# A change to a kernel

A Trainium2 kernel in raw Bass. Each change is traced through the code before it is run; then its result is given, and at the end why.

## The inputs

From the reference program:

~~~python
D_MODEL = 1024
BATCH = 1
SEQ = 256
DEPTH = 2
MEM_LEN = 256
EPS = 1e-6
N_Q_HEADS = 16
N_KV_HEADS = 2
HEAD_DIM = 64
WINDOW = 128
BLOCK = 128
N_BUCKETS = 32
MAX_DISTANCE = 128
N_X_HEADS = 4
X_HEAD_DIM = 256
EXPAND = 2
D_INNER = EXPAND * D_MODEL
SSM_HEAD_DIM = 64
N_SSM_HEADS = D_INNER // SSM_HEAD_DIM
N_SSM_GROUPS = 4
HEADS_PER_GROUP = N_SSM_HEADS // N_SSM_GROUPS
D_STATE = 128
CONV_WIDTH = 4
CHUNK = 128
DT_MIN = 1e-3
DT_MAX = 1e-1
D_FF = 2816
N_EXPERTS = 8
TOP_K = 2
Q_W = N_Q_HEADS * HEAD_DIM
KV_W = N_KV_HEADS * HEAD_DIM
XQ_W = N_X_HEADS * X_HEAD_DIM
SWA_IN_W = Q_W + 2 * KV_W + XQ_W
SWA_CAT_W = Q_W + XQ_W
BC_W = N_SSM_GROUPS * D_STATE
CONV_CH = D_INNER + 2 * BC_W
SSM_IN_W = D_INNER + CONV_CH + N_SSM_HEADS + XQ_W
SSM_CAT_W = D_INNER + XQ_W
N_EVEN = (DEPTH + 1) // 2
N_ODD = DEPTH // 2
kernel_name = 'hybrid_swa_ssd_moe_memory_trunk'
~~~

The reference program's inputs, by name, type and shape:

~~~text
x: float32 [1, 256, 1024]
mem: float32 [1, 256, 1024]
g_mix: float32 [2, 1024]
g_ffn: float32 [2, 1024]
g_mem: float32 [2, 1024]
w_mem_kv: float32 [2, 1024, 2048]
rel_bias: float32 [32, 16]
swa_w_in: float32 [1, 1024, 2304]
swa_sinks: float32 [1, 16]
swa_w_out: float32 [1, 2048, 1024]
ssm_w_in: float32 [1, 1024, 6176]
ssm_conv_w: float32 [1, 4, 3072]
ssm_conv_b: float32 [1, 3072]
ssm_dt_bias: float32 [1, 32]
ssm_A_log: float32 [1, 32]
ssm_D: float32 [1, 32]
ssm_g_norm: float32 [1, 2048]
ssm_w_out: float32 [1, 3072, 1024]
ffn_w_gate: float32 [1, 1024, 2816]
ffn_w_up: float32 [1, 1024, 2816]
ffn_w_down: float32 [1, 2816, 1024]
moe_w_router: float32 [1, 1024, 8]
moe_w_gate: float32 [1, 8, 1024, 2816]
moe_w_up: float32 [1, 8, 1024, 2816]
moe_w_down: float32 [1, 8, 2816, 1024]
g_final: float32 [1024]
~~~

## The kernel

This version passes the check below. Parts that the changes do not touch are left out, as marked.

~~~python
import math
from contextlib import ExitStack
import numpy as np
import concourse.bass as bass
from concourse import mybir
F32 = mybir.dt.float32
F32R = mybir.dt.float32r
I32 = mybir.dt.int32
ALU = mybir.AluOpType
ACT = mybir.ActivationFunctionType
AX_X = mybir.AxisListType.X
P = 128
D = 1024
KD = D // P
NT = 2
S = NT * P
EPS = 1e-6
NEG = -1e30
HQ, HD = 16, 64
NB, MAX_DIST = 32, 128
HX, XD = 4, 256
DI = 2048
KI = DI // P
NH = 32
G, HPG, PH = 4, 8, 64
KBC = 8
CW = 4
FF = 2816
NE = 8
FC = FF // 256
PC_MIX, PC_FFN, PC_MEM = 0, 16, 32
PC_CW = 48
PC_CB = PC_CW + 24 * CW
PC_GN = PC_CB + 24
PC_RT = PC_GN + KI
PC_N = PC_RT + KD * NE
PR_SINK, PR_DTB, PR_ALOG, PR_D, PR_N = 0, 16, 48, 80, 112
C_ID, C_TRI, C_SU, C_J, C_ONE, C_IO, C_ST, C_LT, C_E, C_K, C_N = 0, 128, 256, 384, 512, 640, 768, 896, 960, 968, 992
RING = 3
HIS, LOS = 3, 2
AHEAD = 3
GATHER_BANK = (7, 0, 1, 7)
FCJ = 6
UJ = 33
SLOTS = P
OVER = 3
UNIT = 2048
# ... lines 48 to 69 left out
def weight_units(a):
    def cols(w, c0, n):
        return w.rearrange("(t p) n -> p t n", p=P)[:, :, c0:c0 + n]
    def kb(w, kg, n):
        return w.rearrange("(t p) n -> p t n", p=P)[:, 4 * kg:4 * kg + 4, 512 * n:512 * n + 512]
    units = []
    for layer in range(2):
        if layer == 1:
            units += [(kb(a["swa_w_out"][0], kg, n), "b") for n in range(2) for kg in range(4)]
        mk = a["w_mem_kv"][layer]
        units += [(cols(mk, 256 * j, 256), "a") for j in range(4)]
        units += [(kb(mk, kg, 2 + n), "b") for n in range(2) for kg in range(2)]
        if layer == 0:
            units += [(cols(a["swa_w_in"][0], 256 * j, 256), "a") for j in range(9)]
    ffn = [None] * (3 * FC)
    for c in range(FC):
        ffn[ffn_at(c, 0)] = (cols(a["ffn_w_gate"][0], 256 * c, 256), "a")
        ffn[ffn_at(c, 1)] = (cols(a["ffn_w_up"][0], 256 * c, 256), "a")
        ffn[ffn_at(c, 2)] = (a["ffn_w_down"][0].rearrange("(t p) n -> p t n", p=P)[:, 2 * c:2 * c + 2, :], "d")
    units += ffn
    w = a["ssm_w_in"][0]
    units += [(cols(w, DI + 3072 + NH + 256 * j, 256), "a") for j in range(4)]
    units += [(cols(w, DI + 3072, NH), "t")]
    units += [(cols(w, 2 * DI + 256 * j, 256), "a") for j in range(4)]
    units += [(cols(w, DI + 256 * j, 256), "a") for j in range(8)]
    units += [(kb(w, kg, n), "b") for n in range(4) for kg in range(2)]
    units += [(kb(a["ssm_w_out"][0], kg, n), "b") for n in range(2) for kg in range(6)]
    return units
def ffn_at(c, part):
    if part == 2:
        return 3 * c + 4 if c < FC - 1 else 3 * FC - 1
    return max(3 * c - 1, 0) + part
def job_unit(c, part):
    gate = 0 if c == 0 else 4 + 6 * (c - 1)
    if part == 2:
        return UJ - 1 if c == FCJ - 1 else 30 if c == FCJ - 2 else 8 + 6 * c
    return gate + part * (1 if c == FCJ - 1 else 2)
def trunk(nc, a, out):
    units = weight_units(a)
    OUT0, KV1, FFN0, L1, MOE = 17, 25, 33, 33 + 3 * FC, len(units)
    ctx = ExitStack()
    with ctx:
        def sb(name, shape, dtype=F32, stack=ctx):
            return stack.enter_context(nc.sbuf_tensor(name, shape, dtype))
        def sem(name):
            return ctx.enter_context(nc.semaphore(name))
        ring = sb("ring", [P, RING, UNIT])
        whi = sb("whi", [P, HIS, UNIT], F32R)
        wlo = sb("wlo", [P, LOS, UNIT], F32R)
        x = sb("x", [P, NT, D])
        hT_hi, hT_lo = sb("hT_hi", [P, KD, S], F32R), sb("hT_lo", [P, KD, S], F32R)
# ... lines 121 to 126 left out
            xqT = sb("xqT", [P, KD, S], F32, early)
        with ExitStack() as late:
            y = sb("y", [P, NT, DI], F32, late)
            st = sb("st", [P, G, 512], F32, late)
        sb("pair_a", [P, 6 * D])
        with ExitStack() as early:
            mem = sb("mem", [P, NT, D], F32, early)
        with ExitStack() as late:
            prob = sb("prob", [P, 2, 2, S], F32, late)
            probT = sb("probT", [P, 2, 2 * S], F32, late)
        with ExitStack() as end:
            gfin = sb("gfin", [P, D], F32, end)
        sb("pair_b", [P, 2 * D])
        with ExitStack() as l0:
            xn = sb("xn", [P, NT, D], F32, l0)
        with ExitStack() as l0:
            qT = sb("qT", [P, KD, S], F32, l0)
        with ExitStack() as l1:
            BCT = sb("BCT", [P, KBC, S], F32, l1)
# ... lines 146 to 171 left out
            jobcomb = sb("jobcomb", [P, NT, 1 + NE + OVER], F32, moe)
            overe, jobs = sb("overe", [P, OVER], F32, moe), sb("jobs", [P, 1], F32, moe)
            overe_i, jobs_i = sb("overe_i", [P, OVER], I32, moe), sb("jobs_i", [P, 1], I32, moe)
        sb("pair_e", [P, 2600 + 6 * NT * NH + 2 * P + 512])
        Lm = actf[:, :, :].rearrange("p a (h t) -> p a h t", h=4)
        dec = nt[:, :, :].rearrange("p a (h t) -> p a h t", h=4)
        con = sb("con", [P, C_N])
# ... lines 179 to 190 left out
        brow_dram = nc.dram_tensor("brow_dram", (HQ, 384), F32, kind="Internal").ap()
# ... lines 192 to 198 left out
        selT = cat_hi[:, 21, :].rearrange("p (t s) -> p t s", t=NT)
        memT1_hi, memT1_lo = cat_hi[:, 16:24, :], cat_lo[:, 16:24, :]
        hankel = [c[:, 16:24, :] for c in (cat_hi, cat_lo)]
        hTf = y[:, 0, :].rearrange("p (k s) -> p k s", k=KD)
        grow = y[:, 1, 0:D]
        PB = [ctx.enter_context(nc.psum_tensor(f"PB{i}", [P, 512], F32)) for i in range(8)]
        names = """x_in mem_in par_in rel_in brow_set brow_st hank_in stores units_used mhalf_set nsink_set bias_full brow_done
            kz_zero sq_done var_done rstd_done xn_done tr_full tr_drained s_full mx_done nm_done sd_done exp_done es_done
# ... lines 207 to 211 left out
            yd_full yo_full yo_done yy_done yg_done rt_chain rt_exp final""".split()
        q = {n: sem(n) for n in names}
        raw_in = [sem(f"raw_in{i}") for i in range(RING)]
        drained = [sem(f"drained{i}") for i in range(4)]
        ident = con[:, C_ID:C_ID + P]
        tri = con[:, C_TRI:C_TRI + P]
        su = con[:, C_SU:C_SU + P]
        antiJ = con[:, C_J:C_J + P]
        block = ctx.enter_context(nc.Block())
        def unit_view(n, kind):
            r = ring[:, n % RING, :]
            if kind == "a":
                return r.rearrange("p (k c) -> p k c", k=8)
            if kind == "b":
                return r.rearrange("p (k c) -> p k c", k=4)
            if kind == "d":
                return r.rearrange("p (k c) -> p k c", k=2)
            return r[:, 0:8 * NH].rearrange("p (k c) -> p k c", k=8)
        def parts(n, kind, moe=False):
            k = {"a": 8, "b": 4, "d": 2, "t": 8}[kind]
            w = 8 * NH if kind == "t" else UNIT
            lo = wlo[:, n % LOS, 0:w] if not moe else (hT_lo[:, :, :].rearrange("p k s -> p (k s)") if n % 3 == 2 else wlo[:, n % 3, :])
            return (whi[:, n % HIS, 0:w].rearrange("p (k c) -> p k c", k=k), lo.rearrange("p (k c) -> p k c", k=k))
        def width(n):
            return 8 * NH if n == L1 + 4 else UNIT
        def unit_landed(eng, n, job=0):
            eng.wait_ge(raw_in[n % RING], 16 * (n // RING + 1) + job * (16 * UJ // RING))
        R_MEM0, R_H0, R_MEM1, R_F0, R_H1, R_Y, R_F1, R_FIN = range(8)
        TR_BEFORE = {R_MEM0: 0, R_H0: 4, R_MEM1: 8, R_F0: 12, R_H1: 16, R_Y: 20, R_F1: 28}
        fills, last_unit = {}, []
        for name, start, n, per in (("k0", 0, 4, 1), ("v0", 4, 4, 2), ("q", 8, 4, 1), ("kv", 12, 1, 1), ("xq0", 13, 4, 1),
# ... lines 243 to 245 left out
            last_unit += [start + j if per == 1 else start + per * (j // NT) + per - 1 for j in range(n)]
        def fill_ready(eng, f):
            eng.wait_ge(q["units_used"], last_unit[f] + 1)
        def fills_drained(eng, name):
            end = fills[name] + {"out0": 4, "out1": 4, "xq0": 4, "xq1": 4, "v1": 4, "x": 8}[name]
            for f in range(end - 4, end):
                eng.wait_ge(drained[f % 4], f // 4 + 1)
        @block.sync
        def _(sp):
            sp.dma_start(mem[:, :, :], a["mem"][0].rearrange("(t p) d -> p t d", p=P)).then_inc(q["mem_in"], 16)
            sp.dma_start(pc[:, :], a["pcol"]).then_inc(q["par_in"], 16)
            sp.dma_start(con[:, :], a["const"]).then_inc(q["par_in"], 16)
            sp.dma_start(pr[:, :], a["prow"].partition_broadcast(P).rearrange("p a n -> p (a n)")).then_inc(q["par_in"], 16)
            sp.dma_start(x[:, :, :], a["x"][0].rearrange("(t p) d -> p t d", p=P)).then_inc(q["x_in"], 16)
            def load(n):
                if n >= RING:
                    sp.wait_ge(q["lo_ready"], n - RING + 1)
                src, kind = units[n]
                sp.dma_start(unit_view(n, kind), src).then_inc(raw_in[n % RING], 16)
            for n in range(RING):
                load(n)
            sp.dma_start(rel[:, :], a["rel_bias"]).then_inc(q["rel_in"], 16)
            sp.dma_start(buck[:, :], a["bucket"]).then_inc(q["rel_in"], 16)
            sp.wait_ge(q["brow_done"], 1)
            sp.dma_start(brow_dram, brow[:, :]).then_inc(q["brow_st"], 16)
            sp.wait_ge(q["brow_st"], 16)
            for half in range(2):
                sp.dma_start(hankel[half].bitcast(F32), bass.AP(brow_dram.tensor, 384 * 8 * half, [[1, P], [384, 8], [1, S]])).then_inc(q["hank_in"], 16)
            for n in range(RING, OUT0 + RING):
                load(n)
            sp.wait_ge(q["s_full"], 16)
            sp.dma_start(xn[:, :, :], a["mem"][0].rearrange("(t p) d -> p t d", p=P)).then_inc(q["mem_in"], 16)
            for n in range(OUT0 + RING, MOE):
                load(n)
            sp.wait_ge(q["tr_full"], 28)
            sp.dma_start(grow, a["g_ffn"][1:2, :].partition_broadcast(P).rearrange("p a n -> p (a n)")).then_inc(q["late_in"], 16)
            sp.dma_start(gfin[:, :], a["g_final"].partition_broadcast(P).rearrange("p a n -> p (a n)")).then_inc(q["late_in"], 16)
            def expert_loads(job, e):
                def w(name):
                    return a[name][0, bass.ds(e, 1)].rearrange("e (t p) n -> p (e t) n", p=P)
                srcs = [None] * UJ
                for part, name in enumerate(("moe_w_gate", "moe_w_up")):
                    for c in range(FCJ - 1):
                        for kg in range(2):
                            srcs[job_unit(c, part) + kg] = (w(name)[:, 4 * kg:4 * kg + 4, 512 * c:512 * c + 512], "b")
                    srcs[job_unit(FCJ - 1, part)] = (w(name)[:, :, 512 * (FCJ - 1):FF], "a")
                for c in range(FCJ - 1):
                    for n in range(2):
                        srcs[job_unit(c, 2) + n] = (w("moe_w_down")[:, 4 * c:4 * c + 4, 512 * n:512 * n + 512], "b")
                srcs[job_unit(FCJ - 1, 2)] = (w("moe_w_down")[:, 20:22, :], "d")
                for m, (src, kind) in enumerate(srcs):
                    n = MOE + m
                    sp.wait_ge(q["lo_ready"], n - RING + 1 + job * UJ)
                    sp.dma_start(unit_view(n, kind), src).then_inc(raw_in[n % RING], 16)
            with sp.Fori(0, NE) as e:
                expert_loads(e, e)
            sp.wait_ge(q["jobs_ready"], 1)
            last = sp.value_load(jobs_i[0:1, 0:1], min_val=NE - 1, max_val=NE - 1 + OVER)
            with sp.If(last > NE - 1):
                with sp.Fori(NE, last + 1) as job:
                    expert_loads(job, sp.value_load(overe_i[0:1, bass.ds(job - NE, 1)], min_val=0, max_val=NE - 1))
            sp.wait_ge(q["final"], 2)
            sp.dma_start(out[0].rearrange("(t p) d -> p t d", p=P), xn[:, :, :]).then_inc(q["stores"], 16)
            sp.wait_ge(q["stores"], 16)
        @block.gpsimd
        def _(pool):
            pool.memset(mhalf[:, :], -0.5).then_inc(q["mhalf_set"], 1)
            pool.memset(kz[:, :, :, :], 0.0).then_inc(q["kz_zero"], 1)
            pool.memset(vz[:, :, :, :], 0.0).then_inc(q["kz_zero"], 1)
            pool.wait_ge(q["mhalf_set"], 1)
            def rms(r, width):
                for t in range(NT):
                    c = 2 * r + t
                    pool.wait_ge(q["sq_done"], c + 1)
                    pool.tensor_scalar(var[:, c:c + 1], ssq[:, c:c + 1], 1.0 / width, EPS, ALU.mult, ALU.add).then_inc(q["var_done"], 1)
                    pool.wait_ge(q["var_done"], c + 1)
                    pool.tensor_tensor(rstd[:, c:c + 1], var[:, c:c + 1], mhalf[:, :], ALU.pow).then_inc(q["rstd_done"], 1)
            for r in (R_MEM0, R_H0, R_MEM1, R_F0, R_H1):
                rms(r, D)
            pool.wait_ge(q["dt_ready"], 1)
            pool.wait_ge(q["par_in"], 48)
            for s in range(2 * G):
                c, g = divmod(s, G)
                xs = y[:, c, 512 * g:512 * g + 512].rearrange("p (h d) -> p h d", h=HPG)
                for half in range(2):
                    h0 = HPG * g + 4 * half
                    n = 2 * s + half
                    if n >= 2:
                        pool.wait_ge(q["seg_full"], n - 1)
                    pool.tensor_tensor(Lm[:, n % 2], su.unsqueeze(1).to_broadcast([P, 4, P]),
                                       dta[:, c, h0:h0 + 4].unsqueeze(2).to_broadcast([P, 4, P]), ALU.mult).then_inc(q["l_ready"], 1)
                if s == 0:
                    pool.wait_ge(q["xs_ready"], 8)
                    pool.wait_ge(q["eac_done"], 2)
                if s >= 1:
                    pool.wait_ge(q["yd_full"], s)
                pool.tensor_tensor(xdt[:, :, :], xs, dt[:, c, HPG * g:HPG * g + HPG].unsqueeze(2).to_broadcast([P, HPG, PH]),
                                   ALU.mult).then_inc(q["xdt_ready"], 1)
                if c == 0:
                    pool.wait_ge(q["xdt_ready"], s + 1)
                    if s >= 1:
                        pool.wait_ge(q["st_full"], s)
                    pool.tensor_tensor(xde[:, :, :], xdt[:, :, :], toe[:, HPG * g:HPG * g + HPG].unsqueeze(2).to_broadcast([P, HPG, PH]),
                                       ALU.mult).then_inc(q["xde_ready"], 1)
                if s >= 1:
                    pool.wait_ge(q["yy_done"], s)
                pool.tensor_tensor(xsD[:, :, :], xs, pr[:, PR_D + HPG * g:PR_D + HPG * g + HPG].unsqueeze(2).to_broadcast([P, HPG, PH]),
                                   ALU.mult).then_inc(q["xsD_ready"], 1)
            rms(R_Y, DI)
            rms(R_F1, D)
            rms(R_FIN, D)
        @block.scalar
        def _(ac):
            split_next = [0]
            def split_hi(n, job=0, w=UNIT):
                unit_landed(ac, n, job)
                if n >= HIS:
                    ac.wait_ge(q["units_used"], n - HIS + 1 + job * UJ)
                nc.scalar.activation(whi[:, n % HIS, 0:w], ring[:, n % RING, 0:w], ACT.Copy).then_inc(q["hi_ready"], 1)
            def ahead(n):
                while split_next[0] <= n:
                    split_hi(split_next[0], 0, width(split_next[0]))
                    split_next[0] += 1
            def square_sum(r, src, dump):
                for t in range(NT):
                    if t or r:
                        ac.wait_ge(q["sq_done"], 2 * r + t)
                    nc.scalar.activation(dump, src[:, t, :], ACT.Square,
                                         accum_out=ssq[:, 2 * r + t:2 * r + t + 1]).then_inc(q["sq_done"], 1)
            def norm_hi(r, dst, nk):
                f = TR_BEFORE[r]
                for t in range(NT):
                    for k in range(0, nk, 4):
                        ac.wait_ge(q["tr_drained"], f + 1)
                        nc.scalar.activation(dst[:, k:k + 4, P * t:P * t + P], nt[:, f % 2, :].rearrange("p (k s) -> p k s", k=4),
                                             ACT.Copy).then_inc(q["t_hi"], 1)
                        f += 1
            def gemm_out(f, dst, scale=1.0, func=ACT.Copy):
                ahead(last_unit[f] + 2)
                fill_ready(ac, f)
# ... lines 386 to 522 left out
            for s in range(2 * G):
                c, g = divmod(s, G)
                for half in range(2):
# ... lines 526 to 530 left out
                    if c == 0 and half == 0:
                        ac.wait_ge(q["bt_full"], s + 1)
                        nc.scalar.activation(btok[:, :], PB[7][:, 256:384], ACT.Copy).then_inc(q["btok_done"], 1)
                if c == 0:
                    ac.wait_ge(q["st_full"], s + 1)
                    nc.scalar.activation(st[:, g, :], PB[6][:, :], ACT.Copy).then_inc(q["st_done"], 1)
            for i in range(8):
                if i >= 2:
# ... lines 539 to 544 left out
            ahead(last_unit[fills["out1"] + 3] + 2)
            fills_drained(ac, "out1")
            square_sum(R_F1, x, dump)
            ahead(MOE + AHEAD - 1)
            for t in range(NT):
                ac.wait_ge(q["hn_mul"], t + 1)
                nc.scalar.activation(hn_hi[:, t, :], xn[:, t, :], ACT.Copy).then_inc(q["hn_ready"], 1)
            ac.wait_ge(q["rt_chain"], 4)
            nc.scalar.activation(pe8[:, :, :], nv1[:, :, :], ACT.Exp).then_inc(q["rt_exp"], 1)
            def gather_out(job, i):
                ac.wait_ge(q["ga_full"], 4 * job + i + 1)
                dst = (xg_hi, xg_lo)[i // 2][:, 4 * (i % 2):4 * (i % 2) + 4, :]
                nc.scalar.activation(dst, PB[GATHER_BANK[i]][:, :].rearrange("p (k s) -> p k s", k=4), ACT.Copy).then_inc(q["ga_done"], 1)
            for i in range(4):
                gather_out(0, i)
            ac.wait_ge(q["jobs_ready"], 1)
            last_job = ac.value_load(jobs_i[0:1, 0:1], min_val=NE - 1, max_val=NE - 1 + OVER)
            def expert(job, last):
                done = [AHEAD]
                def ahead_job(m):
                    while done[0] <= min(m, UJ - 1 if last else UJ - 1 + AHEAD):
                        split_hi(MOE + done[0], job)
                        done[0] += 1
                def used(m):
                    ac.wait_ge(q["units_used"], MOE + m + 1 + job * UJ)
                def silu(c):
                    w = 512 if c < FCJ - 1 else 256
                    m = job_unit(c, 0) + (1 if c < FCJ - 1 else 0)
                    ahead_job(m + AHEAD)
                    used(m)
                    nc.scalar.activation(actf[:, c % 2, 0:w], PB[2 * (c % 2)][:, 0:w], ACT.Silu).then_inc(q["e_silu"], 1)
                def turn_hi(c):
                    nk = 4 if c < FCJ - 1 else 2
                    ac.wait_ge(q["e_t"], FCJ * job + c + 1)
                    nc.scalar.activation(aT_hi[:, c % 2, 0:nk, :], PB[4][:, 0:P * nk].rearrange("p (k s) -> p k s", k=nk), ACT.Copy).then_inc(q["e_thi"], 1)
                silu(0)
                silu(1)
                turn_hi(0)
                ahead_job(7 + AHEAD)
                ac.wait_ge(q["selT_full"], job + 1)
                nc.scalar.activation(selT, PB[7][:, 0:S].rearrange("p (t s) -> p t s", t=NT), ACT.Copy).then_inc(q["selT_done"], 1)
                for c in range(2, FCJ - 1):
                    silu(c)
                    turn_hi(c - 1)
                silu(FCJ - 1)
                turn_hi(FCJ - 2)
                ahead_job(29 + AHEAD)
                if not last:
                    gather_out(job + 1, 0)
                    gather_out(job + 1, 1)
                ahead_job(30 + AHEAD)
                turn_hi(FCJ - 1)
                if not last:
                    gather_out(job + 1, 2)
                    ahead_job(31 + AHEAD)
                    gather_out(job + 1, 3)
                ahead_job(32 + AHEAD)
                used(UJ - 1)
                for n in range(2):
                    nc.scalar.activation(y_hi[:, 512 * n:512 * n + 512], PB[5 + n][:, :], ACT.Copy).then_inc(q["yhi_done"], 1)
            with ac.Fori(0, last_job) as job:
                expert(job, False)
# ... lines 607 to 609 left out
        @block.vector
        def _(ve):
            split_next = [0]
            def split_lo(n, job=0, w=UNIT, moe=False):
                ve.wait_ge(q["hi_ready"], n + 1 + job * UJ)
                if not moe and n >= LOS:
                    ve.wait_ge(q["units_used"], n - LOS + 1)
                lo = parts(n, "d", True)[1].rearrange("p k c -> p (k c)") if moe else wlo[:, n % LOS, 0:w]
                ve.tensor_tensor(lo, ring[:, n % RING, 0:w], whi[:, n % HIS, 0:w].bitcast(F32), ALU.subtract).then_inc(q["lo_ready"], 1)
            def ahead(n):
                while split_next[0] <= n:
                    m = split_next[0]
                    if m == MOE:
                        ve.wait_ge(q["units_used"], m - 1)
                    split_lo(m, 0, width(m), m >= MOE)
                    split_next[0] += 1
            def norm_T(r, src, g0, dst, width, into):
                nk = width // P
                for t in range(NT):
                    c = 2 * r + t
                    ve.wait_ge(q["rstd_done"], c + 1)
                    ve.tensor_scalar(into[:, t, :], src[:, t, :], rstd[:, c:c + 1], None, ALU.mult).then_inc(q["xn_done"], 1)
                f0 = TR_BEFORE[r]
                order = [(t, k) for t in range(NT) for k in range(0, nk, 4)]
                def lo(i):
                    t, k = order[i]
                    ve.wait_ge(q["t_hi"], f0 + i + 1)
                    d = (slice(None), slice(k, k + 4), slice(P * t, P * t + P))
                    ve.tensor_tensor(dst[1][d], nt[:, (f0 + i) % 2, :].rearrange("p (k s) -> p k s", k=4), dst[0][d].bitcast(F32),
                                     ALU.subtract).then_inc(q["t_lo"], 1)
                for i, (t, k) in enumerate(order):
                    f = f0 + i
                    ve.wait_ge(q["tr_full"], f + 1)
                    if f >= 2 and dst is not None:
                        ve.wait_ge(q["t_lo"], f - 1)
                    prod = hTf[:, k:k + 4, P * t:P * t + P] if dst is None else nt[:, f % 2, :].rearrange("p (k s) -> p k s", k=4)
                    ve.tensor_tensor(prod, PB[4 + f % 2][:, :].rearrange("p (k s) -> p k s", k=4),
                                     pc[:, g0 + k:g0 + k + 4].unsqueeze(2).to_broadcast([P, 4, P]), ALU.mult).then_inc(q["tr_drained"], 1)
                    if i and dst is not None:
                        lo(i - 1)
                if dst is not None:
                    lo(len(order) - 1)
# ... lines 652 to 689 left out
                ve.tensor_tensor(cat_lo[d], src, cat_hi[d].bitcast(F32), ALU.subtract).then_inc(q["cat_done"], 1)
# ... lines 691 to 699 left out
            def add_out(name):
                for n in range(2):
                    for t in range(NT):
                        f = fills[name] + 2 * n + t
                        ahead(last_unit[f] + 2)
                        fill_ready(ve, f)
                        xv = x[:, t, 512 * n:512 * n + 512]
                        ve.tensor_tensor(xv, xv, PB[f % 4][:, :], ALU.add).then_inc(drained[f % 4], 1)
                fills_drained(ve, name)
# ... lines 709 to 844 left out
                    ve.tensor_tensor(yv, yv, zs[:, i % 2, :], ALU.mult).then_inc(q["yg_done"], 1)
            norm_T(R_Y, y, PC_GN, (cat_hi, cat_lo), DI, y)
            add_out("out1")
            ahead(MOE + AHEAD - 1)
            norm_T(R_F1, x, PC_FFN + 8, None, D, xn)
            chain = 0
            def rlink(i):
                nonlocal chain
                chain += 1
                i.then_inc(q["rt_chain"], 1)
                ve.wait_ge(q["rt_chain"], chain)
            ve.wait_ge(q["lg_full"], 1)
            rlink(ve.tensor_copy(lg[:, :, :], PB[0][:, 0:16].rearrange("p (t e) -> p t e", t=NT)))
            rlink(ve.tensor_reduce(s8[:, :], lg[:, :, :], AX_X, ALU.max))
# ... lines 859 to 869 left out
            ve.wait_ge(q["top_done"], 1)
            ve.wait_ge(q["late_in"], 32)
            for t in range(NT):
                ve.tensor_tensor(xn[:, t, :], xn[:, t, :], grow, ALU.mult).then_inc(q["hn_mul"], 1)
            ve.wait_ge(q["rt_exp"], 1)
            rlink(ve.tensor_tensor(pe8[:, :, :], pe8[:, :, :], top[:, :, :], ALU.mult))
            rlink(ve.tensor_reduce(s8[:, :], pe8[:, :, :], AX_X, ALU.add))
# ... lines 877 to 886 left out
            def choose(job):
                for t in range(NT):
                    i = ve.tensor_scalar(sel[:, t, :], con[:, C_IO:C_IO + P], jobpos[:, t, bass.ds(job, 1)], None, ALU.is_equal)
                i.then_inc(q["sel_ready"], 1)
            choose(0)
            for t in range(NT):
                ve.wait_ge(q["hn_ready"], t + 1)
                i = ve.tensor_tensor(hn_lo[:, t, :], xn[:, t, :], hn_hi[:, t, :].bitcast(F32), ALU.subtract)
            i.then_inc(q["hn_ready"], 1)
            before_of = cmp1[:, 0]
            rlink(ve.tensor_tensor(before_of, full[:, :].unsqueeze(1).to_broadcast([P, NE, NE]),
                                   con[:, C_LT:C_LT + 64].rearrange("p (e j) -> p e j", e=NE), ALU.mult))
            rlink(ve.tensor_reduce(before[:, :], before_of, AX_X, ALU.add))
# ... lines 900 to 919 left out
            def scatter_add(job, i):
                t, n = divmod(i, 2)
                ve.wait_ge(q["sc_full"], 4 * job + i + 1)
                xv = x[:, t, 512 * n:512 * n + 512]
                ve.scalar_tensor_tensor(out=xv, in0=PB[7][:, :], scalar=jobcomb[:, t, bass.ds(job, 1)], in1=xv,
                                        op0=ALU.mult, op1=ALU.add).then_inc(q["sc_done"], 1)
            def expert(job, last):
                done = [AHEAD]
                def ahead_job(m):
                    while done[0] <= min(m, UJ - 1 if last else UJ - 1 + AHEAD):
                        split_lo(MOE + done[0], job, moe=True)
                        done[0] += 1
                def times_up(c):
                    w = 512 if c < FCJ - 1 else 256
                    m = job_unit(c, 1) + (1 if c < FCJ - 1 else 0)
                    ahead_job(m + AHEAD)
                    ve.wait_ge(q["units_used"], MOE + m + 1 + job * UJ)
                    ve.wait_ge(q["e_silu"], FCJ * job + c + 1)
                    ve.tensor_tensor(actf[:, c % 2, 0:w], actf[:, c % 2, 0:w], PB[2 * (c % 2) + 1][:, 0:w], ALU.mult).then_inc(q["e_act"], 1)
                def turn_lo(c):
                    nk = 4 if c < FCJ - 1 else 2
                    ve.wait_ge(q["e_thi"], FCJ * job + c + 1)
                    ve.tensor_tensor(aT_lo[:, c % 2, 0:nk, :], PB[4][:, 0:P * nk].rearrange("p (k s) -> p k s", k=nk),
                                     aT_hi[:, c % 2, 0:nk, :].bitcast(F32), ALU.subtract).then_inc(q["e_tlo"], 1)
                times_up(0)
                scatter_add(job, 0)
                ahead_job(4 + AHEAD)
                scatter_add(job, 1)
                ahead_job(5 + AHEAD)
                scatter_add(job, 2)
                turn_lo(0)
                ahead_job(6 + AHEAD)
                scatter_add(job, 3)
                times_up(1)
                for c in range(2, FCJ - 1):
                    ahead_job(job_unit(c, 0) + 1 + AHEAD)
                    turn_lo(c - 1)
                    if c == 2 and not last:
                        ve.wait_ge(q["selT_full"], job + 1)
                        choose(job + 1)
                    times_up(c)
                ahead_job(28 + AHEAD)
                turn_lo(FCJ - 2)
                times_up(FCJ - 1)
                ahead_job(30 + AHEAD)
                turn_lo(FCJ - 1)
                ahead_job(32 + AHEAD)
                for n in range(2):
                    ve.wait_ge(q["yhi_done"], 2 * job + n + 1)
                    ve.tensor_tensor(y_lo[:, 512 * n:512 * n + 512], PB[5 + n][:, :], y_hi[:, 512 * n:512 * n + 512].bitcast(F32),
                                     ALU.subtract).then_inc(q["ylo_done"], 1)
            with ve.Fori(0, last_job) as job:
                expert(job, False)
# ... lines 973 to 981 left out
        def _(pe):
            mm = nc.tensor.matmul
            def mm3(out, lhs, rhs, start, stop):
                mm(out, lhs[0], rhs[0], start=start, stop=False)
                mm(out, lhs[0], rhs[1], start=False, stop=False)
                return mm(out, lhs[1], rhs[0], start=False, stop=stop)
            def cut(pair, *index):
                return pair[0][index], pair[1][index]
            ALL = slice(None)
# ... lines 991 to 1005 left out
            def split_ready(n, job=0):
                pe.wait_ge(q["lo_ready"], n + 1 + job * UJ)
# ... lines 1008 to 1191 left out
            for s in range(2 * G):
                c, g = divmod(s, G)
                BT, CT = BCT[:, g, P * c:P * c + P], BCT[:, G + g, P * c:P * c + P]
# ... lines 1195 to 1283 left out
            def expert(job, last_one):
                def rows(c, part):
# ... lines 1286 to 1288 left out
                    m = job_unit(c, part)
                    if c == FCJ - 1:
                        split_ready(MOE + m, job)
                        w = parts(MOE + m, "a", True)
                        for k in range(KD):
                            last = mm3(bank[:, 0:256], cut(xg, ALL, k), cut(w, ALL, k), k == 0, k == KD - 1)
                        last.then_inc(q["units_used"], 1)
                    for kg in range(0 if c == FCJ - 1 else 2):
                        split_ready(MOE + m + kg, job)
                        w = parts(MOE + m + kg, "b", True)
                        for k in range(4):
                            last = mm3(bank[:, :], cut(xg, ALL, 4 * kg + k), cut(w, ALL, k), kg == 0 and k == 0, kg == 1 and k == 3)
                        last.then_inc(q["units_used"], 1)
                        yield kg
                def turn(c):
# ... lines 1304 to 1310 left out
                def down(c, n):
                    m = job_unit(c, 2) + n
                    split_ready(MOE + m, job)
                    if n == 0:
                        pe.wait_ge(q["e_tlo"], FCJ * job + c + 1)
                    w = parts(MOE + m, "b", True)
                    for k in range(4):
                        last = mm3(PB[5 + n][:, :], cut(aT, ALL, c % 2, k), cut(w, ALL, k), c == 0 and k == 0, False)
                    last.then_inc(q["units_used"], 1)
                pe.wait_ge(q["ga_done"], 4 * job + 4)
                for _ in rows(0, 0):
# ... lines 1322 to 1365 left out
                m = UJ - 1
                split_ready(MOE + m, job)
                pe.wait_ge(q["e_tlo"], FCJ * job + c + 1)
                w = parts(MOE + m, "d", True)
                for n in range(2):
                    for k in range(2):
                        last = mm3(PB[5 + n][:, :], cut(aT, ALL, c % 2, k), cut(w, ALL, k, slice(512 * n, 512 * n + 512)), False, k == 1)
                last.then_inc(q["units_used"], 1)
            with pe.Fori(0, last_job) as job:
                expert(job, False)
# ... lines 1376 to 1378 left out
_NAMES = ["x", "mem", "w_mem_kv", "rel_bias", "swa_w_in", "swa_w_out", "ssm_w_in", "ssm_w_out",
          "ffn_w_gate", "ffn_w_up", "ffn_w_down", "moe_w_gate", "moe_w_up", "moe_w_down"]
def kernel(**inputs):
# ... lines 1382 to 1400 left out
    aps = {n: nc.dram_tensor(f"in_{n}", v.shape, F32, kind="ExternalInput").ap() for n, v in arrays.items()}
    out = nc.dram_tensor("out_0", (1, S, D), F32, kind="ExternalOutput").ap()
# ... lines 1403 to 1406 left out
~~~

## The check

Each version is built for the chip and then run in the instruction-level simulator with its race detector on. The run must end, and the outputs must be finite and agree with the reference within bounds. A version can fail by a data race, a semaphore race, a deadlock, NaN or inf, wrong values, a read of memory that it has not written, or a refusal by the build. The simulator fills memory that was never written with NaN and refuses most reads of bytes that still belong to an earlier tile.

## Change 1, to the kernel above

~~~diff
--- before.py
+++ after.py
@@ -38,7 +38,7 @@
 C_ID, C_TRI, C_SU, C_J, C_ONE, C_IO, C_ST, C_LT, C_E, C_K, C_N = 0, 128, 256, 384, 512, 640, 768, 896, 960, 968, 992
 RING = 3
 HIS, LOS = 3, 2
-AHEAD = 3
+ES = 5
 GATHER_BANK = (7, 0, 1, 7)
 FCJ = 6
 UJ = 33
@@ -104,6 +104,10 @@
     if part == 2:
         return UJ - 1 if c == FCJ - 1 else 30 if c == FCJ - 2 else 8 + 6 * c
     return gate + part * (1 if c == FCJ - 1 else 2)
+def slot_before(m):
+    return m - ES if m >= ES else (UJ - 1) // ES * ES + m - UJ - (ES if (UJ - 1) // ES * ES + m >= UJ else 0)
+def slot_uses(i, m):
+    return sum(1 for u in range(m) if u % ES == i)
 def trunk(nc, a, out):
     units = weight_units(a)
     OUT0, KV1, FFN0, L1, MOE = 17, 25, 33, 33 + 3 * FC, len(units)
@@ -127,7 +131,9 @@
             xqT = sb("xqT", [P, KD, S], F32, early)
         with ExitStack() as late:
             y = sb("y", [P, NT, DI], F32, late)
-            st = sb("st", [P, G, 512], F32, late)
+            with ExitStack() as scan:
+                st = sb("st", [P, G, 512], F32, scan)
+            st_hi = sb("st_hi", [P, UNIT], F32R, late)
         sb("pair_a", [P, 6 * D])
         with ExitStack() as early:
             mem = sb("mem", [P, NT, D], F32, early)
@@ -136,9 +142,12 @@
             probT = sb("probT", [P, 2, 2 * S], F32, late)
         with ExitStack() as end:
             gfin = sb("gfin", [P, D], F32, end)
+            grow = sb("grow", [P, D], F32, end)
         sb("pair_b", [P, 2 * D])
         with ExitStack() as l0:
             xn = sb("xn", [P, NT, D], F32, l0)
+        with ExitStack() as experts:
+            xn_lo = sb("xn_lo", [P, UNIT], F32R, experts)
         with ExitStack() as l0:
             qT = sb("qT", [P, KD, S], F32, l0)
         with ExitStack() as l1:
@@ -172,6 +181,7 @@
             jobcomb = sb("jobcomb", [P, NT, 1 + NE + OVER], F32, moe)
             overe, jobs = sb("overe", [P, OVER], F32, moe), sb("jobs", [P, 1], F32, moe)
             overe_i, jobs_i = sb("overe_i", [P, OVER], I32, moe), sb("jobs_i", [P, 1], I32, moe)
+            elo3 = sb("elo3", [P, UNIT], F32R, moe)
         sb("pair_e", [P, 2600 + 6 * NT * NH + 2 * P + 512])
         Lm = actf[:, :, :].rearrange("p a (h t) -> p a h t", h=4)
         dec = nt[:, :, :].rearrange("p a (h t) -> p a h t", h=4)
@@ -199,8 +209,10 @@
         selT = cat_hi[:, 21, :].rearrange("p (t s) -> p t s", t=NT)
         memT1_hi, memT1_lo = cat_hi[:, 16:24, :], cat_lo[:, 16:24, :]
         hankel = [c[:, 16:24, :] for c in (cat_hi, cat_lo)]
-        hTf = y[:, 0, :].rearrange("p (k s) -> p k s", k=KD)
-        grow = y[:, 1, 0:D]
+        hTf = st[:, :, :].rearrange("p g (a s) -> p (g a) s", a=2)
+        eraw = [ring[:, (MOE + i) % RING, :] for i in range(RING)] + [y[:, t, :] for t in range(NT)]
+        ehi = [whi[:, (MOE + i) % HIS, :] for i in range(HIS)] + [hT_hi[:, :, :].rearrange("p k s -> p (k s)"), st_hi[:, :]]
+        elo = [wlo[:, i, :] for i in range(LOS)] + [hT_lo[:, :, :].rearrange("p k s -> p (k s)"), elo3[:, :], xn_lo[:, :]]
         PB = [ctx.enter_context(nc.psum_tensor(f"PB{i}", [P, 512], F32)) for i in range(8)]
         names = """x_in mem_in par_in rel_in brow_set brow_st hank_in stores units_used mhalf_set nsink_set bias_full brow_done
             kz_zero sq_done var_done rstd_done xn_done tr_full tr_drained s_full mx_done nm_done sd_done exp_done es_done
@@ -212,6 +224,7 @@
             yd_full yo_full yo_done yy_done yg_done rt_chain rt_exp final""".split()
         q = {n: sem(n) for n in names}
         raw_in = [sem(f"raw_in{i}") for i in range(RING)]
+        expert_in = [sem(f"expert_in{i}") for i in range(ES)]
         drained = [sem(f"drained{i}") for i in range(4)]
         ident = con[:, C_ID:C_ID + P]
         tri = con[:, C_TRI:C_TRI + P]
@@ -227,15 +240,18 @@
             if kind == "d":
                 return r.rearrange("p (k c) -> p k c", k=2)
             return r[:, 0:8 * NH].rearrange("p (k c) -> p k c", k=8)
-        def parts(n, kind, moe=False):
+        def parts(n, kind):
             k = {"a": 8, "b": 4, "d": 2, "t": 8}[kind]
             w = 8 * NH if kind == "t" else UNIT
-            lo = wlo[:, n % LOS, 0:w] if not moe else (hT_lo[:, :, :].rearrange("p k s -> p (k s)") if n % 3 == 2 else wlo[:, n % 3, :])
-            return (whi[:, n % HIS, 0:w].rearrange("p (k c) -> p k c", k=k), lo.rearrange("p (k c) -> p k c", k=k))
+            pair = (whi[:, n % HIS, 0:w], wlo[:, n % LOS, 0:w]) if n < MOE else (ehi[(n - MOE) % ES], elo[(n - MOE) % ES])
+            return tuple(v.rearrange("p (k c) -> p k c", k=k) for v in pair)
         def width(n):
             return 8 * NH if n == L1 + 4 else UNIT
-        def unit_landed(eng, n, job=0):
-            eng.wait_ge(raw_in[n % RING], 16 * (n // RING + 1) + job * (16 * UJ // RING))
+        def unit_landed(eng, n):
+            eng.wait_ge(raw_in[n % RING], 16 * (n // RING + 1))
+        def expert_landed(eng, m, job):
+            i = m % ES
+            eng.wait_ge(expert_in[i], 16 * (slot_uses(i, m) + 1) + job * (16 * slot_uses(i, UJ)))
         R_MEM0, R_H0, R_MEM1, R_F0, R_H1, R_Y, R_F1, R_FIN = range(8)
         TR_BEFORE = {R_MEM0: 0, R_H0: 4, R_MEM1: 8, R_F0: 12, R_H1: 16, R_Y: 20, R_F1: 28}
         fills, last_unit = {}, []
@@ -277,9 +293,10 @@
             sp.dma_start(xn[:, :, :], a["mem"][0].rearrange("(t p) d -> p t d", p=P)).then_inc(q["mem_in"], 16)
             for n in range(OUT0 + RING, MOE):
                 load(n)
+            sp.wait_ge(q["cat_done"], 24)
+            sp.dma_start(grow[:, :], a["g_ffn"][1:2, :].partition_broadcast(P).rearrange("p a n -> p (a n)")).then_inc(q["late_in"], 16)
+            sp.dma_start(gfin[:, :], a["g_final"].partition_broadcast(P).rearrange("p a n -> p (a n)")).then_inc(q["late_in"], 16)
             sp.wait_ge(q["tr_full"], 28)
-            sp.dma_start(grow, a["g_ffn"][1:2, :].partition_broadcast(P).rearrange("p a n -> p (a n)")).then_inc(q["late_in"], 16)
-            sp.dma_start(gfin[:, :], a["g_final"].partition_broadcast(P).rearrange("p a n -> p (a n)")).then_inc(q["late_in"], 16)
             def expert_loads(job, e):
                 def w(name):
                     return a[name][0, bass.ds(e, 1)].rearrange("e (t p) n -> p (e t) n", p=P)
@@ -294,9 +311,9 @@
                         srcs[job_unit(c, 2) + n] = (w("moe_w_down")[:, 4 * c:4 * c + 4, 512 * n:512 * n + 512], "b")
                 srcs[job_unit(FCJ - 1, 2)] = (w("moe_w_down")[:, 20:22, :], "d")
                 for m, (src, kind) in enumerate(srcs):
-                    n = MOE + m
-                    sp.wait_ge(q["lo_ready"], n - RING + 1 + job * UJ)
-                    sp.dma_start(unit_view(n, kind), src).then_inc(raw_in[n % RING], 16)
+                    k = {"a": 8, "b": 4, "d": 2}[kind]
+                    sp.wait_ge(q["lo_ready"], MOE + slot_before(m) + 1 + job * UJ)
+                    sp.dma_start(eraw[m % ES].rearrange("p (k c) -> p k c", k=k), src).then_inc(expert_in[m % ES], 16)
             with sp.Fori(0, NE) as e:
                 expert_loads(e, e)
             sp.wait_ge(q["jobs_ready"], 1)
@@ -357,14 +374,18 @@
         @block.scalar
         def _(ac):
             split_next = [0]
-            def split_hi(n, job=0, w=UNIT):
-                unit_landed(ac, n, job)
+            def split_hi(n, w):
+                unit_landed(ac, n)
                 if n >= HIS:
-                    ac.wait_ge(q["units_used"], n - HIS + 1 + job * UJ)
+                    ac.wait_ge(q["units_used"], n - HIS + 1)
                 nc.scalar.activation(whi[:, n % HIS, 0:w], ring[:, n % RING, 0:w], ACT.Copy).then_inc(q["hi_ready"], 1)
+            def expert_hi(m, job):
+                expert_landed(ac, m, job)
+                ac.wait_ge(q["units_used"], MOE + slot_before(m) + 1 + job * UJ)
+                nc.scalar.activation(ehi[m % ES], eraw[m % ES], ACT.Copy).then_inc(q["hi_ready"], 1)
             def ahead(n):
                 while split_next[0] <= n:
-                    split_hi(split_next[0], 0, width(split_next[0]))
+                    split_hi(split_next[0], width(split_next[0]))
                     split_next[0] += 1
             def square_sum(r, src, dump):
                 for t in range(NT):
@@ -545,10 +566,14 @@
             ahead(last_unit[fills["out1"] + 3] + 2)
             fills_drained(ac, "out1")
             square_sum(R_F1, x, dump)
-            ahead(MOE + AHEAD - 1)
+            ahead(MOE - 1)
+            for m in range(ES - 1):
+                expert_hi(m, 0)
             for t in range(NT):
                 ac.wait_ge(q["hn_mul"], t + 1)
                 nc.scalar.activation(hn_hi[:, t, :], xn[:, t, :], ACT.Copy).then_inc(q["hn_ready"], 1)
+            ac.wait_ge(q["lg_full"], 1)
+            expert_hi(ES - 1, 0)
             ac.wait_ge(q["rt_chain"], 4)
             nc.scalar.activation(pe8[:, :, :], nv1[:, :, :], ACT.Exp).then_inc(q["rt_exp"], 1)
             def gather_out(job, i):
@@ -560,17 +585,20 @@
             ac.wait_ge(q["jobs_ready"], 1)
             last_job = ac.value_load(jobs_i[0:1, 0:1], min_val=NE - 1, max_val=NE - 1 + OVER)
             def expert(job, last):
-                done = [AHEAD]
+                done = [ES]
                 def ahead_job(m):
-                    while done[0] <= min(m, UJ - 1 if last else UJ - 1 + AHEAD):
-                        split_hi(MOE + done[0], job)
+                    while done[0] < UJ + ES and (slot_before(done[0]) if done[0] < UJ else UJ + slot_before(done[0] - UJ)) <= m:
+                        if done[0] < UJ:
+                            expert_hi(done[0], job)
+                        elif not last:
+                            expert_hi(done[0] - UJ, job + 1)
                         done[0] += 1
                 def used(m):
                     ac.wait_ge(q["units_used"], MOE + m + 1 + job * UJ)
                 def silu(c):
                     w = 512 if c < FCJ - 1 else 256
                     m = job_unit(c, 0) + (1 if c < FCJ - 1 else 0)
-                    ahead_job(m + AHEAD)
+                    ahead_job(m - 1)
                     used(m)
                     nc.scalar.activation(actf[:, c % 2, 0:w], PB[2 * (c % 2)][:, 0:w], ACT.Silu).then_inc(q["e_silu"], 1)
                 def turn_hi(c):
@@ -580,7 +608,7 @@
                 silu(0)
                 silu(1)
                 turn_hi(0)
-                ahead_job(7 + AHEAD)
+                ahead_job(7)
                 ac.wait_ge(q["selT_full"], job + 1)
                 nc.scalar.activation(selT, PB[7][:, 0:S].rearrange("p (t s) -> p t s", t=NT), ACT.Copy).then_inc(q["selT_done"], 1)
                 for c in range(2, FCJ - 1):
@@ -588,17 +616,17 @@
                     turn_hi(c - 1)
                 silu(FCJ - 1)
                 turn_hi(FCJ - 2)
-                ahead_job(29 + AHEAD)
+                ahead_job(29)
                 if not last:
                     gather_out(job + 1, 0)
                     gather_out(job + 1, 1)
-                ahead_job(30 + AHEAD)
+                ahead_job(30)
                 turn_hi(FCJ - 1)
                 if not last:
                     gather_out(job + 1, 2)
-                    ahead_job(31 + AHEAD)
+                    ahead_job(31)
                     gather_out(job + 1, 3)
-                ahead_job(32 + AHEAD)
+                ahead_job(32)
                 used(UJ - 1)
                 for n in range(2):
                     nc.scalar.activation(y_hi[:, 512 * n:512 * n + 512], PB[5 + n][:, :], ACT.Copy).then_inc(q["yhi_done"], 1)
@@ -610,18 +638,18 @@
         @block.vector
         def _(ve):
             split_next = [0]
-            def split_lo(n, job=0, w=UNIT, moe=False):
-                ve.wait_ge(q["hi_ready"], n + 1 + job * UJ)
-                if not moe and n >= LOS:
+            def split_lo(n, w):
+                ve.wait_ge(q["hi_ready"], n + 1)
+                if n >= LOS:
                     ve.wait_ge(q["units_used"], n - LOS + 1)
-                lo = parts(n, "d", True)[1].rearrange("p k c -> p (k c)") if moe else wlo[:, n % LOS, 0:w]
-                ve.tensor_tensor(lo, ring[:, n % RING, 0:w], whi[:, n % HIS, 0:w].bitcast(F32), ALU.subtract).then_inc(q["lo_ready"], 1)
+                ve.tensor_tensor(wlo[:, n % LOS, 0:w], ring[:, n % RING, 0:w], whi[:, n % HIS, 0:w].bitcast(F32),
+                                 ALU.subtract).then_inc(q["lo_ready"], 1)
+            def expert_lo(m, job):
+                ve.wait_ge(q["hi_ready"], MOE + m + 1 + job * UJ)
+                ve.tensor_tensor(elo[m % ES], eraw[m % ES], ehi[m % ES].bitcast(F32), ALU.subtract).then_inc(q["lo_ready"], 1)
             def ahead(n):
                 while split_next[0] <= n:
-                    m = split_next[0]
-                    if m == MOE:
-                        ve.wait_ge(q["units_used"], m - 1)
-                    split_lo(m, 0, width(m), m >= MOE)
+                    split_lo(split_next[0], width(split_next[0]))
                     split_next[0] += 1
             def norm_T(r, src, g0, dst, width, into):
                 nk = width // P
@@ -845,7 +873,9 @@
                     ve.tensor_tensor(yv, yv, zs[:, i % 2, :], ALU.mult).then_inc(q["yg_done"], 1)
             norm_T(R_Y, y, PC_GN, (cat_hi, cat_lo), DI, y)
             add_out("out1")
-            ahead(MOE + AHEAD - 1)
+            ahead(MOE - 1)
+            ve.wait_ge(q["units_used"], MOE)
+            expert_lo(0, 0)
             norm_T(R_F1, x, PC_FFN + 8, None, D, xn)
             chain = 0
             def rlink(i):
@@ -870,7 +900,7 @@
             ve.wait_ge(q["top_done"], 1)
             ve.wait_ge(q["late_in"], 32)
             for t in range(NT):
-                ve.tensor_tensor(xn[:, t, :], xn[:, t, :], grow, ALU.mult).then_inc(q["hn_mul"], 1)
+                ve.tensor_tensor(xn[:, t, :], xn[:, t, :], grow[:, :], ALU.mult).then_inc(q["hn_mul"], 1)
             ve.wait_ge(q["rt_exp"], 1)
             rlink(ve.tensor_tensor(pe8[:, :, :], pe8[:, :, :], top[:, :, :], ALU.mult))
             rlink(ve.tensor_reduce(s8[:, :], pe8[:, :, :], AX_X, ALU.add))
@@ -889,10 +919,14 @@
                     i = ve.tensor_scalar(sel[:, t, :], con[:, C_IO:C_IO + P], jobpos[:, t, bass.ds(job, 1)], None, ALU.is_equal)
                 i.then_inc(q["sel_ready"], 1)
             choose(0)
+            for m in range(1, 3):
+                expert_lo(m, 0)
             for t in range(NT):
                 ve.wait_ge(q["hn_ready"], t + 1)
                 i = ve.tensor_tensor(hn_lo[:, t, :], xn[:, t, :], hn_hi[:, t, :].bitcast(F32), ALU.subtract)
             i.then_inc(q["hn_ready"], 1)
+            for m in range(3, ES):
+                expert_lo(m, 0)
             before_of = cmp1[:, 0]
             rlink(ve.tensor_tensor(before_of, full[:, :].unsqueeze(1).to_broadcast([P, NE, NE]),
                                    con[:, C_LT:C_LT + 64].rearrange("p (e j) -> p e j", e=NE), ALU.mult))
@@ -924,15 +958,18 @@
                 ve.scalar_tensor_tensor(out=xv, in0=PB[7][:, :], scalar=jobcomb[:, t, bass.ds(job, 1)], in1=xv,
                                         op0=ALU.mult, op1=ALU.add).then_inc(q["sc_done"], 1)
             def expert(job, last):
-                done = [AHEAD]
+                done = [ES]
                 def ahead_job(m):
-                    while done[0] <= min(m, UJ - 1 if last else UJ - 1 + AHEAD):
-                        split_lo(MOE + done[0], job, moe=True)
+                    while done[0] < UJ + ES and (slot_before(done[0]) if done[0] < UJ else UJ + slot_before(done[0] - UJ)) <= m:
+                        if done[0] < UJ:
+                            expert_lo(done[0], job)
+                        elif not last:
+                            expert_lo(done[0] - UJ, job + 1)
                         done[0] += 1
                 def times_up(c):
                     w = 512 if c < FCJ - 1 else 256
                     m = job_unit(c, 1) + (1 if c < FCJ - 1 else 0)
-                    ahead_job(m + AHEAD)
+                    ahead_job(m - 1)
                     ve.wait_ge(q["units_used"], MOE + m + 1 + job * UJ)
                     ve.wait_ge(q["e_silu"], FCJ * job + c + 1)
                     ve.tensor_tensor(actf[:, c % 2, 0:w], actf[:, c % 2, 0:w], PB[2 * (c % 2) + 1][:, 0:w], ALU.mult).then_inc(q["e_act"], 1)
@@ -943,27 +980,27 @@
                                      aT_hi[:, c % 2, 0:nk, :].bitcast(F32), ALU.subtract).then_inc(q["e_tlo"], 1)
                 times_up(0)
                 scatter_add(job, 0)
-                ahead_job(4 + AHEAD)
+                ahead_job(4)
                 scatter_add(job, 1)
-                ahead_job(5 + AHEAD)
+                ahead_job(5)
                 scatter_add(job, 2)
                 turn_lo(0)
-                ahead_job(6 + AHEAD)
+                ahead_job(6)
                 scatter_add(job, 3)
                 times_up(1)
                 for c in range(2, FCJ - 1):
-                    ahead_job(job_unit(c, 0) + 1 + AHEAD)
+                    ahead_job(job_unit(c, 0) + 1)
                     turn_lo(c - 1)
                     if c == 2 and not last:
                         ve.wait_ge(q["selT_full"], job + 1)
                         choose(job + 1)
                     times_up(c)
-                ahead_job(28 + AHEAD)
+                ahead_job(28)
                 turn_lo(FCJ - 2)
                 times_up(FCJ - 1)
-                ahead_job(30 + AHEAD)
+                ahead_job(30)
                 turn_lo(FCJ - 1)
-                ahead_job(32 + AHEAD)
+                ahead_job(32)
                 for n in range(2):
                     ve.wait_ge(q["yhi_done"], 2 * job + n + 1)
                     ve.tensor_tensor(y_lo[:, 512 * n:512 * n + 512], PB[5 + n][:, :], y_hi[:, 512 * n:512 * n + 512].bitcast(F32),
@@ -1289,13 +1326,13 @@
                     m = job_unit(c, part)
                     if c == FCJ - 1:
                         split_ready(MOE + m, job)
-                        w = parts(MOE + m, "a", True)
+                        w = parts(MOE + m, "a")
                         for k in range(KD):
                             last = mm3(bank[:, 0:256], cut(xg, ALL, k), cut(w, ALL, k), k == 0, k == KD - 1)
                         last.then_inc(q["units_used"], 1)
                     for kg in range(0 if c == FCJ - 1 else 2):
                         split_ready(MOE + m + kg, job)
-                        w = parts(MOE + m + kg, "b", True)
+                        w = parts(MOE + m + kg, "b")
                         for k in range(4):
                             last = mm3(bank[:, :], cut(xg, ALL, 4 * kg + k), cut(w, ALL, k), kg == 0 and k == 0, kg == 1 and k == 3)
                         last.then_inc(q["units_used"], 1)
@@ -1313,7 +1350,7 @@
                     split_ready(MOE + m, job)
                     if n == 0:
                         pe.wait_ge(q["e_tlo"], FCJ * job + c + 1)
-                    w = parts(MOE + m, "b", True)
+                    w = parts(MOE + m, "b")
                     for k in range(4):
                         last = mm3(PB[5 + n][:, :], cut(aT, ALL, c % 2, k), cut(w, ALL, k), c == 0 and k == 0, False)
                     last.then_inc(q["units_used"], 1)
@@ -1366,7 +1403,7 @@
                 m = UJ - 1
                 split_ready(MOE + m, job)
                 pe.wait_ge(q["e_tlo"], FCJ * job + c + 1)
-                w = parts(MOE + m, "d", True)
+                w = parts(MOE + m, "d")
                 for n in range(2):
                     for k in range(2):
                         last = mm3(PB[5 + n][:, :], cut(aT, ALL, c % 2, k), cut(w, ALL, k, slice(512 * n, 512 * n + 512)), False, k == 1)
~~~

### Trace

1. The diff in order.
 - Constants: `AHEAD` goes, `ES = 5` comes; new `slot_before`, `slot_uses`.
 - Memory: `st` moves into a nested stack, `st_hi` takes its bytes; `grow` joins `gfin`; `xn_lo` joins the `xn` group; `elo3` joins `moe`.
 - Views: `hTf` on `st`; `eraw`, `ehi`, `elo` with five slots each.
 - Semaphores: five `expert_in`; `parts`, `unit_landed` rewritten, `expert_landed` new.
 - SP: `grow`/`gfin` loads wait for `cat_done` 24; expert loads use `slot_before`.
 - Scalar and Vector: `expert_hi`, `expert_lo`, new prologue order, `ahead_job` by slot.
 - PE: `parts` loses its flag.

2. Counts. Units: 8 + 9 = 17, +8 = 25, +8 = 33, +33 = 66, +37 = 103, so MOE = 103 and 103 % 3 = 1. For m = 0..4, `slot_before` gives -3, -2, -1, -5, -4. The last units of slots 0..4 in a job of 33 are 30, 31, 32, 28, 29, which are the same distances from 33. `slot_uses(i, 33)` is 7, 7, 7, 6, 6. Job 1, m = 0 therefore waits for 16 + 112 = 128 on `expert_in0`, its eighth load. m = 30 of job 0 waits for 112, its seventh. The counts agree.

3. Do two loads on one `expert_in` overlap? The load of m = 5 waits for `lo_ready` 104, which is unit 103 subtracted, hence landed and copied. Only one load per slot is ever in flight, so the DMA rule of one semaphore per in-flight slot in the Trainium skill's "DMA: Bandwidth & Descriptors" is kept.

4. Raw slots at the handover. Slots 0, 1, 2 are `ring[1]`, `ring[2]`, `ring[0]`, last used by units 100, 101, 102; the loads wait for `lo_ready` 101, 102, 103. Slots 3 and 4 are `y[:, 0]`, `y[:, 1]`. Before their waits, 99 and 100, SP has passed `sp.wait_ge(q["tr_full"], 28)`, and transposes 20 to 27 are those of `y`. Vector's write of `y` and Scalar's square sum precede them. The buffer called `dump` is not defined in the printed lines; nothing can be claimed about it.

5. High parts. `ehi[0..2]` = `whi[1]`, `whi[2]`, `whi[0]`, last read by units 100, 101, 102; `expert_hi` waits for `units_used` 101, 102, 103. `ehi[3]` is `hT_hi`, whose printed use ends with the SSM input gemms, before unit 91. `ehi[4]` is `st_hi`, on the bytes of `hTf`, which the logits read. Could the copy overwrite `hTf` too early? `ac.wait_ge(q["lg_full"], 1)` stands directly before `expert_hi(ES - 1, 0)`.

6. Low parts. `expert_lo` has no `units_used` wait. `elo[0]` is `wlo[0]`, used by unit 102, while `expert_hi(0, 0)` waits only for 101. `ve.wait_ge(q["units_used"], MOE)` covers it, and covers `wlo[1]` too. Afterwards the high copy's wait concerns the same slot and reaches Vector through `hi_ready`. `elo[4]` = `xn_lo` shares bytes with `xn`. It is written in `for m in range(3, ES)`, after the two `hn_lo` subtractions; Scalar's reads of `xn` are covered by `hn_ready` 2. The final `xn` comes after the last scatter, which PE issues after unit 29.

7. Sizes. `y` 4096 + `st` 2048 = 6144 = 6 * D, and `st_hi` takes 2048 at the base of `st`. `gfin` + `grow` = 2048 = 2 * D. `xn_lo` = 2048. `hTf` is (4 * 2) blocks of 256, the wanted shape. `elo3` adds 2048 words to the `moe` group, against `pair_e` of 2600 + 384 + 256 + 512 = 3752 words. Most of that group is left out, so its sum cannot be formed; 1704 words remain for it.

8. `grow` in the `probT` bytes: is `cat_done` 24 late enough, and reachable? Sixteen steps of layer 0's self-attention, four of its cross part and four of layer 1's make 24, one increment per step. The counting lines are partly left out. On that reading the attention matmuls reading `probT` precede the wait. SP has already issued every load below MOE, so the wait holds up no earlier work.

9. Prologue order. Scalar: square sums, `expert_hi` 0..3, `hn_hi`, `lg_full`, `expert_hi(4)`, exp. Vector: `expert_lo(0)`, norm, logits, `hn_mul`, `rt_exp`, choose, lo 1 and 2, `hn_lo`, lo 3 and 4. `expert_hi(3)` needs only the load gated by `tr_full` 28. `lg_full` needs no Scalar work after the square sums. No circle appears.

10. Ahead loops. Units 33, 34, 35, 36, 37 (next job's 0..4) have predecessors 30, 31, 32, 28, 29. The loop stops at the first that is not ready, so 36 and 37 follow 35 at `ahead_job(32)`; all are produced. The old `m + AHEAD` corresponds to the new `ahead_job(m)`, yet `silu` calls `ahead_job(m - 1)`. Can Vector ask for a high part that Scalar issues too late?

11. First trip. Scalar `silu(1)`: m = 5, `ahead_job(4)` gives hi 9. hi 10 comes only after `turn_hi(0)`. Vector `ahead_job(5)` asks for lo 10 before `scatter_add(job, 2)`. Previously it asked for lo 8, whose high part preceded `silu(1)`. So Vector now waits there for PE's turn 0. This hangs only if PE puts turn 0 behind scatter 3, which needs bank 7 drained of scatter 2. PE's order is left out. Vector's own order, scatter 2, `turn_lo(0)`, unit 6, scatter 3, fits a PE order with turn 0 before scatter 3, and lo 5 to 7 are already made. The hazard stays possible, not shown.

12. Middle trip, c = 2. Vector's `ahead_job(11)` asks for lo 16; Scalar has hi 15 and gives hi 16 in `silu(3)` after `turn_hi(1)`. Turn 1 needs `e_act` of c = 1, already given, and low parts to 15 are out. It proceeds. At c = 4, lo 28 comes from `silu(5)`, whose `ahead_job(27)` reaches hi 32.

13. Last stretch. Vector's `ahead_job(30)` asks for unit 33; Scalar gives it in `ahead_job(30)`, before `turn_hi(5)`, and SP loads it once lo 30 is done. Units 35 to 37 wait for unit 32, which needs `turn_lo(5)`, already issued by Vector. The last job skips them through `elif not last`.

14. Weighing. No printed line shows a race or wrong bytes. The riskiest new access is `xn_lo` over `xn`, closed by its place after `hn_lo`; next is the handover of `wlo[0]`, closed by `units_used` 103. The remaining doubts are PE's order around turn 0, the room in `moe`, and `dump`. The forecast is a pass, with a hang as the first alternative.

Verdict before the run: it passes the check (chance of passing: 77 in 100).

### Result

The version deadlocked.

~~~text
DeadlockException: Deadlock detected!
simulate(): machine quiescent with 13 timeline(s) still parked — deadlock:
  The program has branches, so an instruction said to be still to come may never run.
  Core 0: ACT is stuck at I-1877 (EventSemaphore, just before kernel.py:381): raw_in1 (Sem198) is 544 and must be >= 560. Everything found on this core that adds to it has run; SP I-264 (DMACopy, kernel.py:280) is the last in program order.
  Core 0: PE is stuck at I-9226 (EventSemaphore, just before kernel.py:1037): xn_done (Sem117) is 12 and must be >= 13. DVE I-3705 (TensorScalarPtr, kernel.py:659) would add 1, but comes 10 instructions after I-3688, where DVE is stuck; 1 more instruction would add to it.
  Core 0: SP
~~~

## Trying a fix

ACT's message: `raw_in1` is 544, 34 loads, and must be 560. `unit_landed` asks 16 * (n // 3 + 1), so n = 103, which is MOE; the last load on `raw_in1` is unit 100. The wait comes from `ahead(last_unit[fills["out1"] + 3] + 2)`: `out1` ends at unit 102, so `ahead(104)` runs past the trunk. Formerly units 103 and 104 were loaded on `raw_in`; the change moved them to `expert_in` and left `ahead` unbounded. Vector's `add_out` makes the same call, so `split_lo(103)` is likely where DVE is stuck, before the `xn_done` that PE needs (12 against 13). The message is cut at SP. A repair must stop both `ahead` loops at MOE - 1. Clamping inside them also covers `gemm_out` and left-out callers, and `add_out` serves `out0` unchanged.

~~~diff
--- before.py
+++ after.py
@@ -385,5 +385,5 @@
                 nc.scalar.activation(ehi[m % ES], eraw[m % ES], ACT.Copy).then_inc(q["hi_ready"], 1)
             def ahead(n):
-                while split_next[0] <= n:
+                while split_next[0] <= min(n, MOE - 1):
                     split_hi(split_next[0], width(split_next[0]))
                     split_next[0] += 1
@@ -649,5 +649,5 @@
                 ve.tensor_tensor(elo[m % ES], eraw[m % ES], ehi[m % ES].bitcast(F32), ALU.subtract).then_inc(q["lo_ready"], 1)
             def ahead(n):
-                while split_next[0] <= n:
+                while split_next[0] <= min(n, MOE - 1):
                     split_lo(split_next[0], width(split_next[0]))
                     split_next[0] += 1
~~~

With both loops stopped at unit 102, units 103 to 107 are split once each, by `expert_hi` and `expert_lo`, so `hi_ready` and `lo_ready` keep their counts. Scalar reaches its square sums and Vector its `xn_done`. The run now enters code that the deadlock hid: Vector's wait for lo 10 behind turn 0, the room for `elo3` in `moe`, and `dump` against the loads into `y`. The printed orders fit, so a pass is likelier than not. Chance of passing: 77 in 100.

The patched version failed with a data race.

~~~text
RaceCondition: Single-core race (core 0)
WRITE(xn_lo) without proper synchronization with prior op READ(xn) which is DVE instruction #550, but this WRITE is only synchronized with DVE instructions through #545.
Prior Instruction I-3767 : DVE TensorTensor wait:S[hn_ready]>=1 out=[dt.float32r@cat_lo_set:[[6144, 128], [1, 1024]]] in=[dt.float32@xn_set:[[2048, 128], [1, 1024]], dt.float32@cat_hi_set:[[6144, 128], [1, 1024]]] op=AluOpType.subtract 
Current Instruction I-3773 : DVE TensorTensor wait:S[hi_ready]>=108 out=[dt.float32r@xn_lo_set:[[2048, 128], [1, 2048]]] in=[dt.float32@y_set+2048:[[4096, 128], [1, 2048]], dt.float32@st_hi_set:[[2048, 128], [1, 2048]]] op=AluOpType.subtract  update:S[lo_ready]++1
~~~

### A second try, on top of the first

The first fault is gone: the run is past units 103 to 106, and a race that it hid shows. I-3773 waits for `hi_ready` 108, so it is `expert_lo(4, 0)`, writing `xn_lo`, which the change laid over `xn`. I-3767, DVE #550, is the `hn_lo` subtraction for t = 0 and reads `xn`. Both run on DVE; the writer is synchronized through #545 only, and program order does not count as a wait. Trace step 6 took it for one. Scalar's reads are covered by `hn_ready` 2, Vector's by nothing. Its second subtraction gives the third count, so Vector must wait for 3 before `xn_lo`; in-order completion brings t = 0 with it. The other printed `expert_lo` slots are freed through PE's `units_used`.

~~~diff
--- before.py
+++ after.py
@@ -926,4 +926,5 @@
                 i = ve.tensor_tensor(hn_lo[:, t, :], xn[:, t, :], hn_hi[:, t, :].bitcast(F32), ALU.subtract)
             i.then_inc(q["hn_ready"], 1)
+            ve.wait_ge(q["hn_ready"], 3)
             for m in range(3, ES):
                 expert_lo(m, 0)
~~~

The two `hn_hi` copies and the second subtraction give `hn_ready` its 3, all issued before the wait, so it cannot hang, and it orders both reads of `xn` before `xn_lo` is written. Later writes of slot 4 follow PE's use. Remaining risk lies in what has not yet run: the expert trips with the longer lead and the left-out final norm. The counts recounted there agree, so a pass is likely. Chance of passing: 77 in 100.

The patched version passed the check.

The pass confirms clamps and wait together, though not on a chip; the run of the first try tested the clamps alone, the wait never ran alone. Together they cure both faults and keep the five slots. The wait also holds `expert_lo(3, 0)`, which could run before it. "The other printed `expert_lo` slots are freed through PE's `units_used`" is too wide: `elo3` is first written on bytes of left-out tensors. Whether left-out lines call `ahead` directly cannot be read here.

## Why change 1 failed

The first rule comes from code and message: a wait for more than a semaphore holds plus all that the program can still add to it never ends. Before the change the overrun was harmless, because expert units used `raw_in` and `ahead` handled them too. A chip would hang as well, since the debugging-hangs page of the Trainium skill names unsatisfiable semaphore waits as a cause.

The second rule comes from the race message of the first try: in this check, a write over bytes that an earlier compute instruction of the same engine reads needs a wait, direct or through another engine, that covers that read's completion, or an explicit drain between the two. The runs show this for the race detector; they do not show that a chip would read wrong bytes here. Before the change no expert low part lay on `xn`; they went to `wlo` and `hT_lo`, so the pair could not meet.

The trace in hindsight. The forecast was wrong. Step 9 finds no circle, and there is none; a wait for increments that nothing makes hangs without one, and the step misses it. It lists Scalar's prologue from the square sums on and skips the unchanged line two lines above, `ahead(last_unit[fills["out1"] + 3] + 2)`; on Vector it skips `add_out("out1")`. The assumption was that `ahead(MOE - 1)` bounds the old split path. Step 2 already had MOE = 103, so the largest argument, 102 + 2, could be seen to pass it.

Step 9 also says that "`lg_full` needs no Scalar work after the square sums", which is false. Vector runs `expert_lo(0, 0)` before the norm that feeds the logits, and that waits for `hi_ready` 104, which `expert_hi(0, 0)` gives after the square sums. Nor does `expert_hi(3)` need "only the load gated by `tr_full` 28": it waits for `units_used` 99 too. Neither slip made the hang.

Step 10 checked the loops inside the expert job and not the lookahead that crosses into the expert units. Step 11 spent its care on a possible hang around turn 0; the patched version keeps those calls and passed, so that hazard did not stop it.

Steps 6 and 14 call the write of `xn_lo` over `xn` closed by its place after `hn_lo`. That is program order alone, and the run of the first try refused it as a race. Step 14's "No printed line shows a race or wrong bytes" falls with it, for both instructions of the race are printed. The slot and semaphore counts of step 2 hold on recount.

To carry over. When a change moves part of a stream of loads to new semaphores or helpers, evaluate every unchanged lookahead call near the boundary with its largest argument, and compare each wait with the total that the changed program adds to that semaphore. Where a write lands on bytes that an earlier instruction still reads, under whatever name, look for a wait, direct or through another engine, that covers the read, even between instructions of one engine, where an explicit drain serves too.
